# A change to a kernel

A Trainium2 kernel in Tile. Each change is traced through the code before it is run; then its result is given, and at the end why.

## The inputs

From the reference program:

~~~python
D_MODEL = 1024
BATCH = 1
SEQ = 256
DEPTH = 1
RET_HEADS = 4
RET_HEAD_DIM = D_MODEL // 2 // RET_HEADS
RET_WIDTH = RET_HEADS * RET_HEAD_DIM
RET_CHUNK = 128
DN_HEADS = 4
DN_HEAD_DIM = D_MODEL // 2 // DN_HEADS
DN_WIDTH = DN_HEADS * DN_HEAD_DIM
DN_CHUNK = 64
CONV_WIDTH = 4
ROPE_THETA = 10000.0
N_GROUPS = 4
EXPERTS_PER_GROUP = 8
N_EXPERTS = N_GROUPS * EXPERTS_PER_GROUP
TOP_K = 2
D_EXPERT = D_MODEL // 2
N_MOD = 6
NORM_EPS = 1e-6
IN_COLS = 4 * RET_WIDTH + 4 * DN_WIDTH + 2 * DN_HEADS
N_MIXERS = 4
EPS = 1e-6
POOL_WINDOWS = (2, 4, 8, 16)
POOL_GROUP = D_MODEL // len(POOL_WINDOWS)
S5_GROUP = 16
S5_GROUPS = D_MODEL // S5_GROUP
S5_STATE = 64
S5_DT_MIN = 1e-3
S5_DT_MAX = 1e-1
LRU_WIDTH = D_MODEL
LRU_BLOCKS = 4
LRU_BLOCK = LRU_WIDTH // LRU_BLOCKS
LRU_CONV = 4
LRU_C = 8.0
SB_HEADS = 16
SB_HEAD_DIM = D_MODEL // SB_HEADS
SB_Q_BLOCK = 128
FFN_HIDDEN = 2816
FFN_CONV = 3
_drawn_inputs = setup_inputs
def setup_inputs(seed=0):
    out = dict(first_inputs(seed))
    for name, value in second_inputs(seed + 1).items():
        if name != "x":
            out[name + "_2"] = value
    return out
def setup_inputs(seed=0):
    import zlib
    import numpy as np
    out = dict(_drawn_inputs(seed))
    spreads = {}
    factors = {'norm1_w': 3.449,
     'dn_norm_w': 4.595,
     'norm2_w': 3.37,
     'b_group': 23.52,
     'b_expert': 4.678,
     'final_norm_w': 102.77,
     'norm_mix_g_2': 74.585,
     'norm_ffn_g_2': 17.694,
     'pool_b_2': 123.33,
     'ffn_conv_b_2': 34.54}
    for name, (base, spread) in spreads.items():
        noise = np.random.default_rng([zlib.crc32(name.encode()), seed]).standard_normal(out[name].shape)
        drawn = base * np.exp(spread * noise) if base else spread * noise
        out[name] = __import__('jax').numpy.asarray(drawn.astype(out[name].dtype))
    for name, factor in factors.items():
        out[name] = (out[name] * factor).astype(out[name].dtype)
    return out
~~~

## The kernel

This version passes the check below. Parts that the changes do not touch are left out, as marked.

~~~python
import math
from contextlib import ExitStack
import numpy as np
import concourse.bass as bass
import concourse.tile as tile
from concourse import mybir
F32 = mybir.dt.float32
F32R = mybir.dt.float32r
I32 = mybir.dt.int32
U32 = mybir.dt.uint32
AF = mybir.ActivationFunctionType
ALU = mybir.AluOpType
# ... lines 13 to 15 left out
D = 1024
T = 256
NE = 32
SLOTS = 64
DE = 512
FH = 2816
DH = 128
EPS = 1e-6
# ... lines 24 to 30 left out
NSPLIT = 4
# ... lines 32 to 36 left out
NFS = 4
# ... lines 38 to 44 left out
ADA = {'L1': 's4 s5', 'L2': 'e4', 'L3': 's6', 'L4': 'e5', 'L5': 's7 e6', 'E': 'e7', 'F': 's10', 'G': 'e10', 'J': 's11', 'K': 'e11'}
# ... lines 46 to 49 left out
NPOOL = (0, 1)
SCRATCH = 1024
def _consts():
# ... lines 53 to 55 left out
    a["ident"] = np.eye(128, dtype=f)
    a["ones"] = np.ones((128, 128), f)
    a["ustrict"] = (j[:, None] < j[None, :]).astype(f)
    a["iota"] = np.broadcast_to(np.arange(65, dtype=f), (128, 65))
    a["eps"] = np.full((128, 1), EPS, f)
    inv = (f(10000.0) ** (-np.arange(0, DH, 2, dtype=f) / f(DH))).astype(f)
# ... lines 62 to 80 left out
    p_["dec"] = (dec * DH ** -0.5).astype(f).reshape(128, -1)
    band = np.zeros((128, 4, 3, 128))
    for g, w in enumerate(WINDOWS):
        s, t = np.arange(T)[:, None], np.arange(T)[None, :]
        b = ((s <= t) & (s > t - w)) / np.minimum(t + 1, w) - (s == t)
        band[:, g, 0] = b[:128, :128]
        band[:, g, 1] = b[:128, 128:]
        band[:, g, 2] = b[128:, 128:]
    p_["band"] = band.astype(f).reshape(128, -1)
    def pack(d):
        off, cols, n = {}, [], 0
        for k, v in d.items():
            off[k] = (n, n + v.shape[1])
            cols.append(np.ascontiguousarray(v, dtype=f))
            n += v.shape[1]
        return np.ascontiguousarray(np.concatenate(cols, 1)), off
# ... lines 97 to 103 stand in the diff
    SM_OFF[_k] = (_n, _n + _w)
    _n += _w
NSM = _n
def layout(inp):
    f = np.float32
    g = {k: np.asarray(v) for k, v in inp.items()}
    def colT(v):
        return np.ascontiguousarray(v.reshape(-1, 128).T)
    def tiles(w, n):
        k = w.shape[0] // 128
        return np.ascontiguousarray(w.reshape(k, 128, w.shape[1] // n, n).transpose(2, 1, 0, 3))
    def rep(v):
        return np.broadcast_to(np.asarray(v).reshape(1, -1), (128, v.size))
    o = {}
    o["x"] = np.ascontiguousarray(g["x"][0])
    o["pos"] = np.ascontiguousarray(g["positions"][0].reshape(2, 128).T)
    sm = {}
    sm["cT"] = colT(g["c"][0])
    sm["n1T"] = colT(g["norm1_w"][0])
    sm["n2T"] = colT(g["norm2_w"][0])
    sm["badaT"] = colT(g["b_ada"][0])
    sm["convw"] = g["conv_w"][0].T.reshape(12, 128, 4).transpose(1, 0, 2).reshape(128, 48)
    sm["alog"] = rep(np.concatenate([g["a_log"][0]] * 2))
    sm["dt"] = rep(np.concatenate([g["dt_bias"][0]] * 2))
    sm["dnw"] = rep(g["dn_norm_w"][0])
    sm["bge"] = rep(np.concatenate([g["b_group"][0], np.full(4, -NEG, f), g["b_expert"][0]]))
# ... lines 130 to 139 stand in the diff
    ab = np.zeros((D, 32), f)
    ab[:, :8] = w_in[:, 4096:]
    o["wab"] = np.ascontiguousarray(ab.reshape(8, 128, 32).transpose(1, 0, 2))
    wr = np.zeros((D, 64), f)
    wr[:, :4] = g["w_group"][0]
    wr[:, 8:40] = g["w_expert"][0]
    o["wr"] = np.ascontiguousarray(wr.reshape(8, 128, 64).transpose(1, 0, 2))
    o["w_out"] = tiles(g["w_out"][0], 512)
    o["w1"] = np.ascontiguousarray(g["w1"][0].reshape(NE, 8, 128, DE).transpose(0, 2, 1, 3))
    o["w3"] = np.ascontiguousarray(g["w3"][0].reshape(NE, 8, 128, DE).transpose(0, 2, 1, 3))
    o["w2"] = np.ascontiguousarray(g["w2"][0].reshape(NE, 4, 128, D).transpose(0, 2, 1, 3))
    o["pool_w"] = np.ascontiguousarray(g["pool_w_2"][0].reshape(4, 2, 128, 256).transpose(2, 0, 1, 3))
    fw = g["ffn_w_in_2"][0].reshape(8, 128, 2, 11, 256).transpose(3, 1, 0, 2, 4)
    o["ffn_w_in"] = np.ascontiguousarray(fw.reshape(11, 128, 8, 512))
    fo = g["ffn_w_out_2"][0].reshape(22, 128, D).transpose(1, 0, 2)
    o["ffn_w_out"] = np.ascontiguousarray(fo)
    o["ca"], o["cf"], o["cp"], o["cd"] = CA, CF, CP, CD
    return o
def build(ctx, tc, io, out, dbg=None):
    nc = tc.nc
    V, S, G, PE = nc.vector, nc.scalar, nc.gpsimd, nc.tensor
    per = ctx.enter_context(tc.tile_pool(name="per", bufs=1))
    rings = {q: ctx.enter_context(tc.tile_pool(name="ring" + q, bufs=RING_A)) for q in "ef"}
    rings["h"] = ctx.enter_context(tc.tile_pool(name="ringh", bufs=1))
    slots = []
    pp = ctx.enter_context(tc.tile_pool(name="pp", bufs=4, space=PSUM))
    ptag = ["pa"]
    def bank(tag=None):
        return pp.tile([128, 512], F32, name="ps", tag=tag or ptag[0])
    def wload(src, k, n, q=None):
        if q is None:
            q = slots.pop(0)
            slots.append(q)
# ... lines 173 to 176 left out
    def copy(dst, src):
        _alt[0] ^= 1
        if _alt[0]:
            V.tensor_copy(dst, src)
        else:
            S.activation(dst, src, AF.Copy)
    def affine(dst, src, a, b):
# ... lines 184 to 186 left out
        else:
            S.activation(dst, src, AF.Identity, scale=a, bias=b)
    def dump(name, ap):
        if dbg is not None and name in dbg:
            nc.gpsimd.dma_start(dbg[name], ap)
    sm = per.tile([128, NSM], F32, name="sm")
    nc.sync.dma_start(sm, io["small"])
    ca = per.tile([128, CA.shape[1]], F32, name="ca")
    def smv(k):
        a, b = SM_OFF[k]
        return sm[:, a:b]
    def cav(k):
        a, b = CA_OFF[k]
        return ca[:, a:b]
    ident = cav("ident")
    eps = cav("eps")
    x1 = per.tile([128, 2, D], F32, name="x1")
    g2b = per.tile([128, D], F32, name="g2b")
# ... lines 205 to 208 left out
    def rinv(dst, ss, dim):
        S.activation(dst, ss, AF.Sqrt, scale=1.0 / dim, bias=eps)
        V.reciprocal(dst, dst)
    def rsqrt(v, scale, bias):
        V.tensor_scalar(v, v, scale, bias, op0=ALU.mult, op1=ALU.add)
        G.tensor_tensor(v, v, mhalf.to_broadcast(list(v.shape)), op=ALU.pow)
    front = ExitStack()
    fl = front.enter_context(tc.tile_pool(name="frontl", bufs=1, side="right"))
# ... lines 217 to 220 left out
    def ft(shape, name, bufs=None, tag=None, dtype=F32):
        return fp.tile(shape, dtype, name=name, tag=tag or name, **({"bufs": bufs} if bufs else {}))
# ... lines 223 to 226 left out
    def t2(shape, name):
        if ptag[0] == "pa":
            return dp.tile(shape, F32, name=name, tag="t2a", bufs=N2)
        return fp.tile(shape, F32, name=name, tag="t2b", bufs=N2B)
    def split(pool, src, shape, nm, bufs, eng=None, tag=None, heng=None):
        hi = pool.tile(shape, F32R, name=nm + "h", tag=(tag or nm) + "h", bufs=bufs)
        lo = pool.tile(shape, F32R, name=nm + "l", tag=(tag or nm) + "l", bufs=bufs)
        if heng is None:
            S.activation(hi, src, AF.Copy)
        else:
            heng.tensor_copy(hi, src)
        (eng or V).tensor_tensor(lo, src, hi.bitcast(F32), op=ALU.subtract)
        return hi, lo
    def mm3(ps, ah, al, bh, bl, first, last):
        for n, (a, b) in enumerate(((ah, bh), (ah, bl), (al, bh))):
            PE.matmul(ps, lhsT=a, rhs=b, start=first and n == 0, stop=last and n == 2)
# ... lines 243 to 252 left out
    small = {"ca": (ca, io["ca"]), "pos": (pos, io["pos"]), "x": (x1, io["x"].rearrange("(t p) d -> p t d", p=128)),
             "wab": (wab, io["wab"]), "cf": (cf, io["cf"]), "wr": (wr, io["wr"]), "dec": (dect, io["cd"])}
    pairs = [(p, nm, g) for p in range(NE // 2) for nm in ("w1", "w3", "w2") for g in range(2)]
    wt = {}
    def expert_dma(key, room, pieces):
        p, nm, g = key
        k = 4 if nm == "w2" else 8
        wt[key] = room.rearrange("p a n -> p (a n)").rearrange("p (a n) -> p a n", a=k)
        for c in range(0, k, k // pieces):
            nc.sync.dma_start(wt[key][:, c:c + k // pieces], io[nm][2 * p + g][:, c:c + k // pieces])
    def loads(names):
        for i in names.split():
            if i in small:
                nc.sync.dma_start(*small[i])
            elif i[0] == "X":
                room = rings[i[1]].tile([128, 8, 512], F32, name="wt", tag="wt")
                expert_dma(pairs[len(slots)], room, 1)
                slots.append([i[1], room])
            else:
# ... lines 272 to 274 left out
                if part:
                    if n not in d:
                        d[n] = rings[i[-1]].tile([128, 8, 512], F32, name="wt", tag="wt")
                    k = slice(int(part[0]), int(part[1]))
                    nc.sync.dma_start(d[n][:, k], io[src][n][:, k])
                else:
                    d[n] = wload(io[src][n], 8, 512, i[-1])
    loads(LOADS)
    ea = ft([128, 2, 4], "ea")
    S.activation(ea, smv("alog").rearrange("p (t h) -> p t h", t=2), AF.Exp)
    silc = ft([128, 8], "silc")
    S.activation(silc, smv("cT"), AF.Silu)
    srep = fl.tile([128, 8, 32], F32, name="srep")
    G.memset(srep, 0.0)
    V.tensor_copy(srep[:, :, 0], silc)
    mhalf = ft([128, 1], "mhalf")
    G.memset(mhalf, -0.5)
    g1b = fl.tile([128, D], F32, name="g1b")
    modTf = modT.rearrange("p a b -> p (a b)")
    def ada_steps(j, rows, side):
        w = w_ada.pop(j)
        acc = fl.tile([128, 512], F32, name="acc", tag="acc", bufs=NACC)
        if rows:
            G.tensor_tensor(acc.rearrange("p (b c) -> p b c", b=4), ident[:, None, :].to_broadcast([128, 4, 128]),
                            smv("badaT")[:, 4 * j:4 * j + 4, None].to_broadcast([128, 4, 128]), op=ALU.mult)
        if j in ADA_ACT:
            for k in range(8):
                S.activation(w[:, k, :], w[:, k, :], AF.Copy, scale=silc[:, k:k + 1])
                if k % 2:
                    G.tensor_tensor(w[:, k, :], w[:, k, :], w[:, k - 1, :], op=ALU.add)
                    if k > 1:
                        G.tensor_tensor(w[:, k, :] if k < 7 or rows else acc, w[:, k, :], w[:, k - 2, :], op=ALU.add)
                    if k == 7 and rows:
                        G.tensor_tensor(acc, acc, w[:, k, :], op=ALU.add)
                yield
        elif side:
            for k in range(8):
                c = silc[:, k:k + 1]
                if k == 0 and not rows:
# ... lines 314 to 317 left out
        else:
            ps = bank("pa")
            for kk in range(2):
                for q in range(4):
                    PE.matmul(ps[32 * q:32 * q + 32, :], lhsT=srep[:, 2 * q + kk, :], rhs=w[:, 2 * q + kk, :],
# ... lines 323 to 330 left out
    def ada_sum(j, rows=False):
        for _ in ada_steps(j, rows, False):
            pass
    def ada_cols(j):
        acc = sums.pop(j)
        ps = bank("pa")
        if j in SIDE.values():
# ... lines 338 to 340 left out
            col = ps.rearrange("p (b c) -> p b c", c=64)[:, 0:4, 0]
        else:
# ... lines 343 to 345 left out
            col = ps[:, 0:4]
# ... lines 347 to 349 left out
        ps = bank("pa")
        PE.matmul(ps, lhsT=cav("ones"), rhs=acc, start=True, stop=True)
# ... lines 352 to 365 left out
        V.tensor_scalar(n, n, MAGIC, MAGIC, op0=ALU.add, op1=ALU.subtract)
# ... lines 367 to 376 left out
    sr = trig(0.0)
    cr = trig(0.25)
    S.activation(rsn[:, :, 1, :], sr, AF.Sin)
    for hf in range(2):
# ... lines 381 to 407 left out
    for i in range(2):
# ... lines 409 to 414 left out
        hi, lo = hs_[i]
        for k2 in range(2):
            ps = bank().rearrange("p (k t) -> p k t", k=2)
            for k in range(2):
                for t in range(2):
                    kk = 4 * i + 2 * k2 + k
                    PE.transpose(ps[:, k, 128 * t:128 * t + 128], xn[t][:, 128 * kk:128 * kk + 128], ident)
            for k in range(2):
                kk = 4 * i + 2 * k2 + k
# ... lines 424 to 431 left out
        for m in range(4) if KPOOL else ():
            wh, wl = split(fl, w_in[5][:, 4 * i:4 * i + 4, 128 * m:128 * m + 128], [128, 4, 128], "w", NFS,
# ... lines 434 to 436 left out
    def transposed(dst, src, a, b):
        for k2 in range(4):
# ... lines 439 to 442 left out
            for k in range(2):
                kk = 2 * k2 + k
# ... lines 445 to 459 left out
    def conv_silu(w, off, ps=None, first=()):
        first = list(first)
        if ps is None:
            ps = [bank("pb").rearrange("p (i t) -> p i t", i=2) for m in range(2)]
            for m in range(4):
                for k4 in range(2):
                    wh, wl = first.pop(0) if first else next(w)
# ... lines 467 to 476 left out
        for m in range(4):
            c = 4 * (off + m)
            for tap in range(3):
                sh = 3 - tap
# ... lines 481 to 486 left out
        ps = bank().rearrange("p (h c) -> p h c", h=4)
# ... lines 488 to 493 left out
        ps = bank()
# ... lines 495 to 509 left out
    for kk in range(2):
# ... lines 511 to 522 left out
    V.tensor_scalar(beta, beta, 1.0, None, op0=ALU.add)
# ... lines 524 to 530 left out
    V.tensor_scalar(z1, na, 2.0, None, op0=ALU.add)
    V.reciprocal(z1, z1)
    V.tensor_tensor(z1, z1, na, op=ALU.mult)
    z2 = ft([128, 2, 4], "z2")
    V.tensor_tensor(z2, z1, z1, op=ALU.mult)
# ... lines 536 to 539 left out
    V.scalar_tensor_tensor(lnu, lnu, 1.0, z1, op0=ALU.add, op1=ALU.mult)
    V.tensor_scalar(lnu, lnu, 2.0, None, op0=ALU.mult)
    V.scalar_tensor_tensor(xa, xa, 0.0, lnu, op0=ALU.max, op1=ALU.add)
# ... lines 543 to 558 left out
        ps = bank().rearrange("p (h c) -> p h c", h=4)
        PE.matmul(ps, lhsT=cav("ones"), rhs=gm, start=True, stop=True)
# ... lines 561 to 571 left out
    V.tensor_tensor(ak, ak, beta, op=ALU.mult)
# ... lines 573 to 586 left out
        ps = b4()
# ... lines 588 to 592 left out
    ps = to_nat(yk, 0)
# ... lines 594 to 606 left out
        ps = [sixteen() for t in range(2)]
# ... lines 608 to 625 left out
    ps = [bank().rearrange("p (h c) -> p h c", c=32) for t in range(2)]
# ... lines 627 to 635 left out
    ps = [bank().rearrange("p (h c) -> p h c", c=32) for t in range(2)]
# ... lines 637 to 645 left out
    ps = [bank().rearrange("p (h c) -> p h c", c=64) for t in range(2)]
# ... lines 647 to 653 left out
    ps = [bank().rearrange("p (h c) -> p h c", c=64) for t in range(2)]
# ... lines 655 to 659 left out
    ps = [bank().rearrange("p (h c) -> p h c", c=64) for t in range(2)]
# ... lines 661 to 671 left out
    G.tensor_tensor(vk, beta, rk, op=ALU.mult)
    vb = t4([128, 2, 4, DH], "vb")
    for t in range(2):
        ps = to_nat(yv, t)
        V.tensor_tensor(vb[:, t], ps, vk[:, t, :, None].to_broadcast([128, 4, DH]), op=ALU.mult)
    ada("E")
    ps = b4()
# ... lines 679 to 682 left out
    ps = b4()
# ... lines 684 to 689 left out
    ps = b4()
# ... lines 691 to 695 left out
    ps = b4()
# ... lines 697 to 709 left out
        ps = b4()
        for h in range(4):
            PE.matmul(ps[:, h, :], lhsT=ts(yq, h, t), rhs=ts(yk, h, t), start=True, stop=True)
        at = t2([128, 4, 128], "gm")
# ... lines 714 to 720 left out
    ps = b4()
    for h in range(4):
        PE.matmul(ps[:, h, :], lhsT=atT[:, 0, h, :], rhs=u0[:, h, :], start=True, stop=True)
    V.tensor_tensor(dno[:, 0], ps, rq[:, 0, :, None].to_broadcast([128, 4, DH]), op=ALU.mult)
    ps = b4()
# ... lines 726 to 728 left out
    V.tensor_tensor(oi, ps, qe[:, :, None].to_broadcast([128, 4, DH]), op=ALU.mult)
    ps = b4()
    for h in range(4):
        PE.matmul(ps[:, h, :], lhsT=atT[:, 1, h, :], rhs=v1[:, h, :], start=True, stop=True)
    V.tensor_tensor(dno[:, 1], ps, rq[:, 1, :, None].to_broadcast([128, 4, DH]), op=ALU.mult)
# ... lines 734 to 740 left out
    def nat_mm(w, xp, evac, at=None, halfway=None):
        ps = [bank("pb"), bank("pb")]
# ... lines 743 to 745 left out
        for k in range(8):
            if k == 4 and halfway:
                halfway()
            wh, wl = split(fl, w[:, k, :], [128, 512], "w", NFS, G if k in NPOOL else V)
            for t in range(2):
                if t and at == "o1" and k > 7 - NLATE:
                    late.append((k, wh, wl))
                else:
                    mm3(ps[t], xp(0, k, t), xp(1, k, t), wh, wl, k == 0, k == 7)
# ... lines 755 to 757 left out
        for t in range(2):
            for k, wh, wl in late if t else ():
                mm3(ps[t], xp(0, k, t), xp(1, k, t), wh, wl, k == 0, k == 7)
# ... lines 761 to 765 left out
    def rot_proj(j, nm):
        rT = l4([128, 4, T], nm)
        def ev(t, ps):
# ... lines 769 to 771 left out
            for a in range(2):
                V.tensor_tensor(r2[:, :, a, :], pv[:, :, 1 - a, :],
                                rsn[:, t, a, None, :].to_broadcast([128, 4, 64]), op=ALU.mult)
            V.tensor_tensor(r.rearrange("p h a c -> p h (a c)"), ps.rearrange("p (h c) -> p h c", h=4),
                            rcs[:, t].rearrange("p a c -> p (a c)")[:, None, :].to_broadcast([128, 4, 128]), op=ALU.mult)
            V.tensor_tensor(r, r, r2, op=ALU.add)
            p2 = bank("pa").rearrange("p (h c) -> p h c", h=4)
            for h in range(4):
                PE.transpose(p2[:, h, :], r[:, h].rearrange("p a c -> p (a c)"), ident)
            copy(rT[:, :, 128 * t:128 * t + 128], p2)
# ... lines 782 to 789 left out
    proj_nat(2, lambda t, ps: copy(rv[:, t].rearrange("p h c -> p (h c)"), ps))
# ... lines 791 to 793 left out
    for h in range(4):
        ps = bank("pa")
# ... lines 796 to 800 left out
    for t in range(2):
        ps = b4()
# ... lines 803 to 808 left out
        copy(reto[:, t], ps)
    dump("reto", reto)
    def headnorm(o, nm):
        sq = ft([128, 2, 4], nm)
        junk = t2([128, 512], "junk")
        for t in range(2):
            for h in range(4):
                S.activation(junk[:, 128 * h:128 * h + 128], o[:, t, h, :], AF.Square, accum_out=sq[:, t, h:h + 1])
        rsqrt(sq.rearrange("p t h -> p (t h)"), 1.0 / DH, EPS)
        return sq
    def gated(j, o, sq, w):
        def ev(t, ps):
            sg = t2([128, 4, DH], "sg")
            S.activation(sg, ps.rearrange("p (h c) -> p h c", h=4), AF.Silu)
            if w is not None:
                G.tensor_tensor(sg, sg, w[:, None, :].to_broadcast([128, 4, DH]), op=ALU.mult)
            V.tensor_tensor(o[:, t], o[:, t], sq[:, t, :, None].to_broadcast([128, 4, DH]), op=ALU.mult)
# ... lines 826 to 829 left out
    mix.append(gated(7, dno, headnorm(dno, "dsq"), smv("dnw")))
# ... lines 831 to 833 left out
    V.scalar_tensor_tensor(A2, modT[:, 4, :], 1.0, smv("n2T"), op0=ALU.add, op1=ALU.mult)
    B2 = modT[:, 3, :]
    wrB = t2([128, 8, 64], "wrB")
    G.tensor_tensor(wrB, wr, B2[:, :, None].to_broadcast([128, 8, 64]), op=ALU.mult)
    wrA = wr
    G.tensor_tensor(wrA, wr, A2[:, :, None].to_broadcast([128, 8, 64]), op=ALU.mult)
# ... lines 840 to 842 left out
    PE.matmul(psb_[:, :40], lhsT=cav("ones"), rhs=wrs[:, :40], start=True, stop=True)
    rbias = per.tile([128, 40], F32, name="rbias")
    V.tensor_tensor(rbias, psb_[:, :40], smv("bge"), op=ALU.add)
    ptag[0] = "pa"
    mh, ml = [], []
    for i in range(2):
        mh.append(fl.tile([128, 4, T], F32R, name="mh", tag="hh", bufs=2))
        ml.append(fl.tile([128, 4, T], F32R, name="ml", tag="hl", bufs=2))
        for t in range(2):
            ps = b4()
            for h in range(4):
                PE.transpose(ps[:, h, :], mix[i][:, t, 128 * h:128 * h + 128], ident)
            tc_ = slice(128 * t, 128 * t + 128)
            S.activation(mh[i][:, :, tc_], ps, AF.Copy)
            V.tensor_tensor(ml[i][:, :, tc_], ps, mh[i].bitcast(F32)[:, :, tc_], op=ALU.subtract)
# ... lines 858 to 864 left out
    for half in range(2):
        def ev(t, ps):
            tmp = fl.tile([128, 512], F32, name="xo", tag="xo", bufs=1)
            c = slice(512 * half, 512 * half + 512)
            V.tensor_tensor(tmp, ps, g1b[:, c], op=ALU.mult)
            V.tensor_tensor(x1[:, t, c], x1[:, t, c], tmp, op=ALU.add)
            S.activation(ps, x1[:, t, c], AF.Square, accum_out=ss2[:, t, half:half + 1])
            if half:
                logits(half, t)
        def logits(half, t):
            pt = b4()
            for k in range(4):
                PE.transpose(pt[:, k, :], x1[:, t, 512 * half + 128 * k:512 * half + 128 * k + 128], ident)
            xt = fl.tile([128, 4, 128], F32, name="xt", tag="acc", bufs=NACC)
            copy(xt, pt)
            if not half:
                psl.append(bank("pb"))
# ... lines 882 to 884 left out
    dump("x1", x1)
# ... lines 886 to 888 left out
    for (t, c), ps in res.items():
        PE.matmul(ps, lhsT=ident, rhs=x1[:, t, 512 * c:512 * c + 512], start=True, stop=False)
    xg = x1.rearrange("p t d -> p (t d)").rearrange("p (k s) -> p k s", k=8)
    tlws = ExitStack()
    tail_w = {}
    def load_tail():
        ringd.close()
        rings["c"] = ctx.enter_context(tc.tile_pool(name="ringc", bufs=RING_C, reuse_waits="tile"))
        slots[:] = [s for s in slots if s[0] in "efh"] + [["c", None] for i in range(RING_C)]
        tail_w["split"] = ctx.enter_context(tc.tile_pool(name="ffnw", bufs=1, reuse_waits="tile"))
        tlw = tlws.enter_context(tc.tile_pool(name="tailw", bufs=1, reuse_waits="tile"))
        def tw(shape, name):
            return tlw.tile(shape, F32, name=name)
# ... lines 902 to 916 stand in the diff
        return mp.tile(shape, dtype, name=name, tag=tag or name, **({"bufs": bufs} if bufs else {}))
    xh = mt([128, 2, D], "xh", dtype=F32R)
    xl = mt([128, 2, D], "xl", dtype=F32R)
    for t in range(2):
        V.tensor_tensor(ss2[:, t, 0:1], ss2[:, t, 0:1], ss2[:, t, 1:2], op=ALU.add)
    rinv(ss2[:, :, 0], ss2[:, :, 0], D)
    for t in range(2):
        S.activation(xh[:, t, :], x1[:, t, :], AF.Copy, scale=ss2[:, t, 0:1])
    hand = ExitStack()
    hand.enter_context(tc.manual_schedule(engines={ENG.DVE}))
    scratch, used = mt([128, 512], "router", tag="Yl"), [0]
    def sr(shape, name, dtype=F32):
        n = int(np.prod(shape[1:]))
        v = scratch[:, used[0]:used[0] + n]
        used[0] += n
        if dtype != F32:
            v = v.bitcast(dtype)
        return v.rearrange("p (a b) -> p a b", a=shape[1]) if len(shape) > 2 else v
    lg = sr([128, 2, 40], "lg")
# ... lines 936 to 938 left out
    io32 = cav("iota")[:, 0:32]
    mx = sr([128, 2, 8], "mx")
    gi = sr([128, 2, 8], "gi", dtype=U32)
    nmx = sr([128, 2], "nmx")
    pz = sr([128, 2], "pz")
    ge = sr([128, 2, 4], "ge")
# ... lines 945 to 948 left out
    for t in range(2):
        S.activation(ge[:, t, :], lg[:, t, 0:4], AF.Exp, bias=nmx[:, t:t + 1], accum_out=pz[:, t:t + 1])
    ohg = sr([128, 2, 4], "ohg")
    V.tensor_tensor(ohg, cav("iota")[:, None, 0:4].to_broadcast([128, 2, 4]), gi[:, :, 0:1].to_broadcast([128, 2, 4]),
                    op=ALU.not_equal)
    em = sr([128, 2, 32], "em")
    V.scalar_tensor_tensor(em.rearrange("p t (g e) -> p t g e", g=4), ohg[:, :, :, None].to_broadcast([128, 2, 4, 8]), -NEG,
                           lg[:, :, 8:40].rearrange("p t (g e) -> p t g e", g=4), op0=ALU.mult, op1=ALU.add)
    emx = sr([128, 2, 8], "emx")
    ei = sr([128, 2, 8], "ei", dtype=U32)
# ... lines 959 to 961 left out
    enm = sr([128, 2], "enm")
    V.tensor_scalar(enm, emx[:, :, 0], -1.0, None, op0=ALU.mult)
    ee = sr([128, 2, 8], "ee")
    ez = sr([128, 2], "ez")
    for t in range(2):
        S.activation(ee[:, t, :], emx[:, t, :], AF.Exp, bias=enm[:, t:t + 1], accum_out=ez[:, t:t + 1])
    oh = [sr([128, 2, 32], f"oh{i}") for i in range(2)]
    for i in range(2):
        V.tensor_tensor(oh[i], io32[:, None, :].to_broadcast([128, 2, 32]),
                        ei[:, :, i:i + 1].to_broadcast([128, 2, 32]), op=ALU.is_equal)
    M = sr([128, 2, 32], "M")
    V.tensor_tensor(M, oh[0], oh[1], op=ALU.add)
    psk = bank("pa")
    PE.matmul(psk[:, 0:32], lhsT=cav("ustrict"), rhs=M[:, 0, :], start=True, stop=True)
    PE.matmul(psk[:, 32:64], lhsT=cav("ustrict"), rhs=M[:, 1, :], start=True, stop=False)
    PE.matmul(psk[:, 32:64], lhsT=cav("ones"), rhs=M[:, 0, :], start=False, stop=True)
    psn = bank("pa")
    for t in range(2):
        PE.matmul(psn[:, 0:32], lhsT=cav("ones"), rhs=M[:, t, :], start=t == 0, stop=t == 1)
    V.scalar_tensor_tensor(ranks, psk[:, 0:64].rearrange("p (t e) -> p t e", t=2), 1.0, M, op0=ALU.add, op1=ALU.mult)
    def hits(q):
        OH = mt([128, 2, 4, SLOTS], "OH", dtype=F32R)
        V.tensor_tensor(OH, cav("iota")[:, None, None, 1:65].to_broadcast([128, 2, 4, SLOTS]),
                        ranks[:, :, 4 * q:4 * q + 4, None].to_broadcast([128, 2, 4, SLOTS]), op=ALU.is_equal)
        return OH
    OH = hits(0)
    big = sr([128, 1], "bigc")
    V.tensor_reduce(big, psn[:, 0:32], axis=AX.X, op=ALU.max)
    bigi = sr([128, 1], "bigi", dtype=I32)
    V.tensor_copy(bigi, big)
    for t in range(2):
        V.scalar_tensor_tensor(xl[:, t, :], x1[:, t, :], ss2[:, t, 0:1], xh.bitcast(F32)[:, t, :], op0=ALU.mult, op1=ALU.subtract)
    pg = sr([128, 2], "pg")
    V.reciprocal(pg, pz)
    V.reciprocal(ez, ez)
    pe = sr([128, 2, 2], "pe")
    V.tensor_tensor(pe, ee[:, :, 0:2], ez[:, :, None].to_broadcast([128, 2, 2]), op=ALU.mult)
    psum_ = sr([128, 2], "psum_")
    V.tensor_tensor(psum_, pe[:, :, 0], pe[:, :, 1], op=ALU.add)
    V.reciprocal(psum_, psum_)
    V.tensor_tensor(psum_, psum_, pg, op=ALU.mult)
    V.tensor_tensor(pe, pe, psum_[:, :, None].to_broadcast([128, 2, 2]), op=ALU.mult)
    for i in range(2):
        V.tensor_tensor(oh[i], oh[i], pe[:, :, i:i + 1].to_broadcast([128, 2, 32]), op=ALU.mult)
    V.tensor_tensor(gates, oh[0], oh[1], op=ALU.add)
# ... lines 1007 to 1009 left out
    def overflow():
            nmax = nc.values_load(bigi[0:1, 0:1], min_val=0, max_val=T)
            with tc.If(nmax > SLOTS):
                def h2T(k):
                    return xg[:, k, :]
                for k in range(8):
                    ps = bank()
                    for t in range(2):
                        for x in (xh, xl):
                            PE.matmul(ps[:, 128 * t:128 * t + 128], lhsT=x.bitcast(F32)[:, t, 128 * k:128 * k + 128], rhs=ident,
                                      start=x is xh, stop=x is xl)
                    affine(h2T(k), ps[:, :T], A2[:, k:k + 1], B2[:, k:k + 1])
                gov = mt([128, 2, NE], "gov")
                V.tensor_scalar(gov, ranks, float(SLOTS), None, op0=ALU.is_gt)
                V.tensor_tensor(gov, gov, gates, op=ALU.mult)
                with tc.For_i(0, NE, 1) as e:
                    gcol = sr([128, 2], "gcol")
                    V.tensor_copy(gcol, gov[:, :, bass.ds(e, 1)].rearrange("p t o -> p (t o)"))
                    for f in range(4):
# ... lines 1029 to 1035 stand in the diff
                        hs = mt([128, T], "hs", tag="Yh")
                        S.activation(hs, hps[0][:, :T], AF.Silu)
# ... lines 1038 to 1044 stand in the diff
                                PE.matmul(py, lhsT=hs[:, 128 * t:128 * t + 128], rhs=w2b, start=True, stop=True)
                                ty = mt([128, 512], "ty", tag="hidT")
                                V.scalar_tensor_tensor(ty, py, gcol[:, t:t + 1], g2b[:, cs], op0=ALU.mult, op1=ALU.mult)
                                PE.matmul(res[t, c], lhsT=ident, rhs=ty, start=False, stop=False)
                gather(0, OH)
    def gather(q, OH):
        for d4 in range(0, 8, 2 if q else 8):
            dn = range(d4, d4 + (2 if q else 8))
            ps = {d: bank("pa").rearrange("p (d s) -> p d s", d=2) for d in dn[::2]}
            for x in (xh, xl):
                for t, d in [(t, d) for t in range(2) for d in dn] if x is xh else [(t, d) for d in dn for t in range(2)]:
                    PE.matmul(ps[d - d % 2][:, d % 2, :], lhsT=x[:, t, 128 * d:128 * d + 128],
# ... lines 1057 to 1059 left out
    def slot_rows(p, OH):
        pt = bank("pa")
        oh = [OH.bitcast(F32)[:, t, 2 * (p % 2):2 * (p % 2) + 2].rearrange("p g s -> p (g s)") for t in range(2)]
        for t in range(2):
            PE.transpose(pt[:, 128 * t:128 * t + 128], oh[t], ident)
        for t in range(2):
            PE.matmul(pt[:, T:T + 2], lhsT=oh[t], rhs=gates[:, t, 2 * p:2 * p + 2], start=t == 0, stop=t == 1)
        oT = mt([128, T], "oT", bufs=2, dtype=F32R)
        copy(oT, pt[:, :T])
        gs = mt([128, 1], "gs", bufs=2)
# ... lines 1070 to 1074 left out
            for y in Y:
                PE.matmul(res[t, c], lhsT=oT[:, 128 * t:128 * t + 128], rhs=y, start=False, stop=False)
    slots[:] = [[q, None] for q in SLOTS_MOE] + slots
    def slot():
        s = slots.pop(0)
        slots.append(s)
        if s[1] is None:
            s[1] = rings[s[0]].tile([128, 8, 512], F32, name="wt", tag="wt")
        return s[1]
    last = NE // 2 - 1
    order = ExitStack()
    order.enter_context(tc.manual_schedule(engines={ENG.PE, ENG.SP}))
# ... lines 1087 to 1093 stand in the diff
        for nm in ("w1", "w3", "w2"):
            if p == NE // 2 - 1:
                k = 4 if nm == "w2" else 8
                for g in range(2):
                    wt[p, nm, g] = slot().rearrange("p a n -> p (a n)").rearrange("p (a n) -> p a n", a=k)
                for c in range(0, k, k // 4):
                    for g in range(2):
                        nc.sync.dma_start(wt[p, nm, g][:, c:c + k // 4], io[nm][2 * p + g][:, c:c + k // 4])
                continue
            for g in range(2):
                if (p, nm, g) not in wt:
                    expert_dma((p, nm, g), slot(), PIECES if pairs.index((p, nm, g)) in FINE else 1)
        if p == NE // 2 - 1:
            nc.sync.dma_start(tail_w["pw"], io["pool_w"])
            nc.sync.dma_start(tail_w["cp"], io["cp"])
        ph = []
        for nm in ("w1", "w3"):
            ps = bank("pa")
            for k in range(8):
                for g in range(2):
# ... lines 1114 to 1125 stand in the diff
        hidT = mt([128, 4, 128], "hidT")
        copy(hidT, ps)
        if p % 2 and p < last:
            OH = hits(p // 2 + 1)
            gather(p // 2 + 1, OH)
        if p < last:
            nxt = slot_rows(p + 1, OH)
        py = [bank("pa"), bank("pa")]
        for i in range(8):
            c, f = (i % 2, i // 2) if p == NE // 2 - 1 else (i // 4, i % 4)
            for g in range(2):
                PE.matmul(py[c][64 * g:64 * g + 64, :], lhsT=hidT[:, f, 64 * g:64 * g + 64],
                          rhs=wt[p, "w2", g][:, f, 512 * c:512 * c + 512], start=f == 0, stop=f == 3)
        Y = []
        for c in range(2):
            g2c = g2b[:, 512 * c:512 * c + 512]
            if p == last:
                Y.append(mt([128, 512], "Yf", tag="Yh" if c == 0 else "Yl"))
# ... lines 1144 to 1146 left out
            yh, yl = (mt([128, 512], "Y" + i, dtype=F32R) for i in "hl")
            S.activation(yh, py[c], AF.Copy)
            V.tensor_tensor(yl, py[c], yh.bitcast(F32), op=ALU.subtract)
# ... lines 1150 to 1154 left out
    S.activation(sqw, hid[:, 0:1], AF.Square)
    S.activation(sqw, sqw, AF.Sqrt)
    moe.close()
    slots[:] = [q for q, t in slots]
    tl = ctx.enter_context(tc.tile_pool(name="tail", bufs=1, side="right", reuse_waits="tile"))
    def tt(shape, name, bufs=None, tag=None, dtype=F32):
        return tl.tile(shape, dtype, name=name, tag=tag or name, **({"bufs": bufs} if bufs else {}))
    cp, pw, fwb, pbb = (tail_w[k] for k in ("cp", "pw", "fwb", "pbb"))
    band = cp.rearrange("p (g b c) -> p g b c", g=4, b=3)
    ffng = smv("ffngT")
    junk = tt([128, 512], "junk")
    sq = [tail_w["split"].tile([128, 512], F32R, name="sq", tag="wh", bufs=NSPLIT) for i in range(4)]
    s3 = tt([128, 2, 2], "s3")
    s4 = tt([128, 2, 2], "s4")
    s5 = tt([128, 2, 2], "s5")
# ... lines 1170 to 1177 stand in the diff
        S.activation(sq[2 * t], res[t, c], AF.Square, accum_out=s3[:, t, c:c + 1])
        V.tensor_tensor(v3[:, t, cs], res[t, c], fwb[:, cs], op=ALU.mult)
# ... lines 1180 to 1187 stand in the diff
        else:
            S.activation(sq[1], v3[:, t, cs], AF.Square, accum_out=s4[:, t, c:c + 1])
        if c:
            r3, r4 = s3[:, t, 0:1], s4[:, t, 0:1]
            V.tensor_tensor(r3, r3, s3[:, t, 1:2], op=ALU.add)
            V.scalar_tensor_tensor(r4, r3, EPS, r4, op0=ALU.mult, op1=ALU.add)
            V.tensor_scalar(r4, r4, 1.0 / D, EPS * EPS, op0=ALU.mult, op1=ALU.add)
            S.activation(s4[:, t, 1:2], s4[:, t, 1:2], AF.Sqrt, scale=1.0 / D, bias=r4)
            V.reciprocal(s4[:, t, 1:2], s4[:, t, 1:2])
            rinv(r3, r3, D)
    for t in range(2):
        for c in range(2):
            PE.matmul(res[t, c], lhsT=oT.bitcast(F32)[:, 128 * t:128 * t + 128], rhs=Y[c], start=False, stop=True)
            stats(t, c)
    ps4 = [[bank("pb") for hf in range(2)] for t in range(2)]
    zs = tt([128, 2, D], "zs")
    for t in range(2):
        tc_ = slice(128 * t, 128 * t + 128)
        for hf in range(2):
            ps = bank("pa")
            for k in range(4):
                dd = 4 * hf + k
# ... lines 1210 to 1223 stand in the diff
            for g in (2 * hf, 2 * hf + 1):
                for s_ in range(t + 1):
                    PE.matmul(ps[:, 256 * (g % 2):256 * (g % 2) + 256], lhsT=band[:, g, t + s_, :],
# ... lines 1227 to 1264 stand in the diff
    ptag[0] = "pa"
# ... lines 1266 to 1290 stand in the diff
        for f in range(n):
            fi = 4 * q + f
            hh, hl = hid_parts.pop(fi)
            wh, wl = split(tail_w["split"], w[:, f, :], [128, D], "w", NSPLIT, G)
            for t in range(2):
                tc_ = slice(128 * t, 128 * t + 128)
                for c in range(2):
                    cc = slice(512 * c, 512 * c + 512)
                    mm3(po[t][c], hh[:, tc_], hl[:, tc_], wh[:, cc], wl[:, cc], fi == 0, fi == 21)
    for j in range(11):
        up(j)
        if j >= 2 and j % 2 == 0:
            down(j // 2 - 1)
    down(5)
    for t in range(2):
        for c in range(2):
            xs = x1[:, t, 512 * c:512 * c + 512]
# ... lines 1308 to 1310 left out
def kernel(**inputs):
# ... lines 1312 to 1315 left out
    io = {k[3:]: nc.dram_tensor(k, a.shape, mybir.dt.from_np(a.dtype), kind="ExternalInput").ap() for k, a in arrays.items()}
    out = nc.dram_tensor("out_0", (T, D), F32, kind="ExternalOutput").ap()
    with tile.TileContext(nc) as tc, ExitStack() as ctx:
        build(ctx, tc, io, out)
    r = run_bass_kernel_spmd(nc, [arrays], core_ids=[0])
    return r.results[0]["out_0"].reshape(1, T, D)
~~~

## The check

Each version is built for the chip and then run in the instruction-level simulator with its race detector on. The run must end, and the outputs must be finite and agree with the reference within bounds. A version can fail by a data race, a semaphore race, a deadlock, NaN or inf, wrong values, a read of memory that it has not written, or a refusal by the build. The simulator fills memory that was never written with NaN and refuses most reads of bytes that still belong to an earlier tile. Tile gives a tile its slot at its first write; tiles of one tag take their slots in the order in which the code first writes them, while other ready work may be reordered; a deadlock over slots is found when the kernel is built. The race detector takes semaphore waits and drains, with what follows from them, as order. Queue order serves between TensorE's matmuls and transposes, except in the row-tile case below; on another engine it does not order a compute instruction's write after an earlier compute instruction's read, whatever the distance. It also counts as data races, when nothing orders them, two engines on one PSUM bank and 32-partition quadrant, reads included; two matmuls from different row tiles of one tiling mode into one bank and quadrant; and two Pool instructions in which different Q7 cores both read or both write the same 16 partitions, the cores being counted from each operand's start partition. A wait on an engine's compute instruction covers its earlier compute instructions. Most reads of SBUF or PSUM bytes last written under another tensor's name are refused, padding included.

## Change 1, to the kernel above

~~~diff
--- before.py
+++ after.py
@@ -97,7 +97,7 @@
     return pack(a), pack(f_), p_["band"], p_["dec"]
 (CA, CA_OFF), (CF, CF_OFF), CP, CD = _consts()
 SMALL = [("cT", 8), ("n1T", 8), ("n2T", 8), ("badaT", 48), ("convw", 48), ("alog", 8), ("dt", 8), ("dnw", 128),
-         ("bge", 40), ("fnT", 8), ("mixgT", 8), ("ffngT", 8), ("fconvw", 132), ("fconvb", 44)]
+         ("bge", 40), ("fnT", 8), ("mixgT", 8), ("ffngT", 8), ("pbT", 8), ("psT", 8), ("fconvw", 132), ("fconvb", 44)]
 SM_OFF = {}
 _n = 0
 for _k, _w in SMALL:
@@ -130,10 +130,11 @@
     sm["fnT"] = colT(g["final_norm_w"])
     sm["mixgT"] = colT(g["norm_mix_g_2"][0])
     sm["ffngT"] = colT(g["norm_ffn_g_2"][0])
+    sm["pbT"] = colT(g["pool_b_2"][0])
+    sm["psT"] = colT(g["pool_scale_2"][0])
     sm["fconvw"] = g["ffn_conv_w_2"][0].T.reshape(44, 128, 3).transpose(1, 0, 2).reshape(128, 132)
     sm["fconvb"] = colT(g["ffn_conv_b_2"][0])
     o["small"] = np.ascontiguousarray(np.concatenate([sm[k] for k, _ in SMALL], 1).astype(f, copy=False))
-    o["rows"] = np.ascontiguousarray(np.stack([g["final_norm_w"], g["pool_b_2"][0], g["pool_scale_2"][0]]).reshape(1, -1))
     o["w_ada"] = tiles(g["w_ada"][0], 512)
     w_in = g["w_in"][0]
     o["w_in"] = tiles(np.ascontiguousarray(w_in[:, :4096]), 512)
@@ -902,15 +903,19 @@
         cp = tw([128, CP.shape[1]], "cp")
         pw = tw([128, 4, 2, 256], "pw")
         rows = tw([128, 3, D], "rows")
-        rf = rows.rearrange("p i d -> p (i d)")
-        nc.sync.dma_start(rf[0:1, :], io["rows"])
-        V.tensor_tensor(rows[0:1, 1, :], rows[0:1, 1, :], rows[0:1, 2, :], op=ALU.mult)
-        for i in range(6):
-            ps = bank("pa")
-            PE.matmul(ps, lhsT=cav("ones")[0:1, :], rhs=rf[0:1, 512 * i:512 * i + 512], start=True, stop=True)
-            copy(rf[:, 512 * i:512 * i + 512], ps)
         fwb, psb = rows[:, 0, :], rows[:, 2, :]
-        tail_w.update(cp=cp, pw=pw, fwb=fwb, pbb=rows[:, 1, :], psb=psb)
+        tail_w.update(cp=cp, pw=pw, rows=rows, fwb=fwb, pbb=rows[:, 1, :], psb=psb, pool=tlw)
+    def tail_rows():
+        bp = tail_w["pool"].tile([128, 8], F32, name="bp", tag="bp")
+        V.tensor_tensor(bp, smv("pbT"), smv("psT"), op=ALU.mult)
+        for i, col in enumerate((smv("fnT"), bp, smv("psT"))):
+            for hf in range(2):
+                dg = tail_w["pool"].tile([128, 4, 128], F32, name="dg", tag="dg", bufs=2)
+                G.tensor_tensor(dg, ident[:, None, :].to_broadcast([128, 4, 128]),
+                                col[:, 4 * hf:4 * hf + 4, None].to_broadcast([128, 4, 128]), op=ALU.mult)
+                ps = bank("pa")
+                PE.matmul(ps, lhsT=cav("ones"), rhs=dg.rearrange("p b c -> p (b c)"), start=True, stop=True)
+                copy(tail_w["rows"][:, i, 512 * hf:512 * hf + 512], ps)
     moe = ExitStack()
     mp = moe.enter_context(tc.tile_pool(name="moe", bufs=1, side="right", reuse_waits="tile"))
     def mt(shape, name, bufs=None, tag=None, dtype=F32):
@@ -1029,7 +1034,7 @@
                         hps = [bank(), bank()]
                         for i, nm in enumerate(("w1", "w3")):
                             for k4 in range(0, 8, 4):
-                                wb = mt([128, 4, 128], "wb", tag="hid")
+                                wb = mt([128, 4, 128], "wb", tag="Yl")
                                 nc.sync.dma_start(wb, io[nm][bass.ds(e, 1), :, k4:k4 + 4, 128 * f:128 * f + 128].rearrange("o p k n -> (o p) k n"))
                                 for k in range(k4, k4 + 4):
                                     PE.matmul(hps[i][:, :T], lhsT=wb[:, k - k4, :], rhs=h2T(k), start=k == 0, stop=k == 7)
@@ -1038,7 +1043,7 @@
                         V.tensor_tensor(hs, hs, hps[1][:, :T], op=ALU.mult)
                         for c in range(2):
                             cs = slice(512 * c, 512 * c + 512)
-                            w2b = mt([128, 512], "wb", tag="hid")
+                            w2b = mt([128, 512], "wb", tag="Yl")
                             nc.sync.dma_start(w2b, io["w2"][bass.ds(e, 1), :, f, cs].rearrange("o p n -> (o p) n"))
                             for t in range(2):
                                 py = bank()
@@ -1087,7 +1092,6 @@
     for key in pairs[8:11]:
         expert_dma(key, slot(), 1)
     gather(0, OH)
-    overflow()
     for p in range(NE // 2):
         if p == 12:
             load_tail()
@@ -1114,12 +1118,17 @@
                     PE.matmul(ps[64 * g:64 * g + 64, :], lhsT=xg[:, k, 128 * (p % 2) + 64 * g:128 * (p % 2) + 64 * g + 64], rhs=wt[p, nm, g][:, k, :],
                               start=k == 0, stop=k == 7)
             ph.append(ps)
+            if nm == "w1":
+                hid = mt([128, DE], "hid")
+                S.activation(hid, ps, AF.Silu)
+                if not p:
+                    overflow()
         oT, gs = slot_rows(0, OH) if not p else nxt
-        hid = mt([128, DE], "hid")
-        S.activation(hid, ph[0], AF.Silu)
         V.scalar_tensor_tensor(hid, ph[1], gs, hid, op0=ALU.mult, op1=ALU.mult)
         if p:
             scatter(*prev, 1)
+        if p == 13:
+            tail_rows()
         ps = b4()
         for f in range(4):
             PE.transpose(ps[:, f, :], hid[:, 128 * f:128 * f + 128], ident)
@@ -1170,8 +1179,6 @@
     v3 = tt([128, 2, D], "v3")
     xT = tt([128, 8, T], "dT")
     mf, psb = smv("mixgT"), tail_w["psb"]
-    for g in range(4):
-        G.tensor_tensor(pw[:, g], pw[:, g], psb[:, None, 256 * g:256 * g + 256].to_broadcast([128, 2, 256]), op=ALU.mult)
     def stats(t, c):
         cs = slice(512 * c, 512 * c + 512)
         tc_ = slice(128 * t, 128 * t + 128)
@@ -1180,8 +1187,12 @@
         ps = bank("pa").rearrange("p (h c) -> p h c", h=4)
         for d in range(4):
             PE.transpose(ps[:, d, :], v3[:, t, 512 * c + 128 * d:512 * c + 128 * d + 128], ident)
-        V.tensor_tensor(xT[:, 4 * c:4 * c + 4, tc_], ps, mf[:, 4 * c:4 * c + 4, None].to_broadcast([128, 4, 128]),
-                        op=ALU.mult)
+        if t:
+            for d in range(4):
+                S.activation(xT[:, 4 * c + d, tc_], ps[:, d, :], AF.Copy, scale=mf[:, 4 * c + d:4 * c + d + 1])
+        else:
+            V.tensor_tensor(xT[:, 4 * c:4 * c + 4, tc_], ps, mf[:, 4 * c:4 * c + 4, None].to_broadcast([128, 4, 128]),
+                            op=ALU.mult)
         if c and t:
             V.scalar_tensor_tensor(sq[3], v3[:, t, cs], 1.0, v3[:, t, cs], op0=ALU.mult, op1=ALU.mult,
                                    accum_out=s4[:, t, c:c + 1])
@@ -1210,14 +1221,15 @@
                 PE.matmul(ps[:, 256 * (k // 2):256 * (k // 2) + 256], lhsT=xT[:, dd, tc_], rhs=pw[:, dd // 2, dd % 2, :],
                           start=k % 2 == 0, stop=k % 2 == 1)
             cs = slice(512 * hf, 512 * hf + 512)
-            if hf:
-                V.tensor_scalar(zs[:, t, cs], ps, s4[:, t, 1:2], None, op0=ALU.mult)
-            else:
-                S.activation(zs[:, t, cs], ps, AF.Copy, scale=s4[:, t, 1:2])
+            V.scalar_tensor_tensor(zs[:, t, cs], ps, s4[:, t, 1:2], psb[:, cs], op0=ALU.mult, op1=ALU.mult)
     for t in range(2):
         V.scalar_tensor_tensor(x1[:, t, :], v3[:, t, :], s3[:, t, 0:1], pbb, op0=ALU.mult, op1=ALU.add)
     pre = []
     w0 = wload(io["ffn_w_in"][0], 8, 512)
+    def pre_split(i, vg):
+        c = 256 * vg + 128 * i
+        pre.append(split(tail_w["split"], w0[:, :, c:c + 128], [128, 8, 128], "w", NSPLIT))
+    pre_split(0, 0)
     for t in range(2):
         for hf in range(2):
             ps = ps4[t][hf]
@@ -1227,38 +1239,43 @@
                               rhs=zs[:, s_, 256 * g:256 * g + 256], start=s_ == 0, stop=s_ == t)
             cs = slice(512 * hf, 512 * hf + 512)
             V.tensor_tensor(x1[:, t, cs], x1[:, t, cs], ps, op=ALU.add)
-            S.activation(junk, x1[:, t, cs], AF.Square, accum_out=s5[:, t, hf:hf + 1])
-        r5 = s5[:, t, 1:2]
-        V.tensor_scalar(s5[:, t, 0:1], s5[:, t, 0:1], 1.0 / D, EPS, op0=ALU.mult, op1=ALU.add)
-        S.activation(r5, r5, AF.Sqrt, scale=1.0 / D, bias=s5[:, t, 0:1])
-        V.reciprocal(r5, r5)
-        for hf in range(2):
-            cs = slice(512 * hf, 512 * hf + 512)
-            V.tensor_scalar(v3[:, t, cs], x1[:, t, cs], r5, None, op0=ALU.mult)
     dump("x4", x1)
-    for i in range(2):
-        for vg in range(2):
-            c = 256 * vg + 128 * i
-            pre.append(split(tail_w["split"], w0[:, :, c:c + 128], [128, 8, 128], "w", NSPLIT))
-    gh, gl = [], []
     tlws.close()
     ffp = ExitStack()
     ff = ffp.enter_context(tc.tile_pool(name="ffn", bufs=1, side="right", reuse_waits="tile"))
-    for k2 in range(4):
-        ps = bank("pa").rearrange("p (k t) -> p k t", k=2)
+    def rows_T(x, hi, lo):
+        for k2 in range(4):
+            ps = bank("pa").rearrange("p (k t) -> p k t", k=2)
+            for t in range(2):
+                for k in range(2):
+                    PE.transpose(ps[:, k, 128 * t:128 * t + 128], x[:, t, 128 * (2 * k2 + k):128 * (2 * k2 + k) + 128], ident)
+            for k in range(2):
+                kk = 2 * k2 + k
+                S.activation(hi[:, kk, :], ps[:, k, :], AF.Copy, scale=ffng[:, kk:kk + 1])
+            for k in range(2):
+                kk = 2 * k2 + k
+                V.scalar_tensor_tensor(lo[:, kk, :], ps[:, k, :], ffng[:, kk:kk + 1], hi.bitcast(F32)[:, kk, :],
+                                       op0=ALU.mult, op1=ALU.subtract)
+    gh, gl = (ff.tile([128, 8, T], F32R, name="g" + c, tag="g" + c) for c in "hl")
+    gh0, gl0 = tt([128, 8, T], "gh0", tag="dT", dtype=F32R), tt([128, 8, T], "gl0", tag="zs", dtype=F32R)
+    rows_T(x1, gh0, gl0)
+    for i, vg in ((0, 1), (1, 0), (1, 1)):
+        pre_split(i, vg)
+    r5 = ff.tile([128, T], F32, name="r5", tag="r5")
+    def norm_row():
+        psr = bank("pa")
         for t in range(2):
-            for k in range(2):
-                PE.transpose(ps[:, k, 128 * t:128 * t + 128], v3[:, t, 128 * (2 * k2 + k):128 * (2 * k2 + k) + 128], ident)
-        h = ff.tile([128, 2, T], F32R, name="gh", tag="gh", bufs=4)
-        l = ff.tile([128, 2, T], F32R, name="gl", tag="gl", bufs=4)
-        for k in range(2):
-            g = ffng[:, 2 * k2 + k:2 * k2 + k + 1]
-            S.activation(h[:, k, :], ps[:, k, :], AF.Copy, scale=g)
-        for k in range(2):
-            g = ffng[:, 2 * k2 + k:2 * k2 + k + 1]
-            V.scalar_tensor_tensor(l[:, k, :], ps[:, k, :], g, h.bitcast(F32)[:, k, :], op0=ALU.mult, op1=ALU.subtract)
-            gh.append(h[:, k, :])
-            gl.append(l[:, k, :])
+            for hf in range(2):
+                S.activation(junk, x1[:, t, 512 * hf:512 * hf + 512], AF.Square, accum_out=s5[:, t, hf:hf + 1])
+            r = s5[:, t, 1:2]
+            V.tensor_scalar(s5[:, t, 0:1], s5[:, t, 0:1], 1.0 / D, EPS, op0=ALU.mult, op1=ALU.add)
+            S.activation(r, r, AF.Sqrt, scale=1.0 / D, bias=s5[:, t, 0:1])
+            V.reciprocal(r, r)
+            dg = ff.tile([128, 128], F32, name="dg", tag="dg", bufs=2)
+            V.tensor_scalar(dg, ident, r, None, op0=ALU.mult)
+            PE.matmul(psr[:, 128 * t:128 * t + 128], lhsT=cav("ones"), rhs=dg, start=True, stop=True)
+            V.tensor_scalar(v3[:, t], x1[:, t], r, None, op0=ALU.mult)
+        S.activation(r5, psr[:, :T], AF.Copy)
     cw, cb = smv("fconvw"), smv("fconvb")
     ptag[0] = "pb"
     po = [[bank() for c in range(2)] for t in range(2)]
@@ -1266,25 +1283,38 @@
     hid_parts = {}
     def up(j):
         w = wload(io["ffn_w_in"][j], 8, 512) if j else None
-        for i in range(2):
-            ys = []
-            for vg in range(2):
-                m = 22 * vg + 2 * j + i
-                c = 256 * vg + 128 * i
-                wh, wl = split(tail_w["split"], w[:, :, c:c + 128], [128, 8, 128], "w", NSPLIT) if j else pre.pop(0)
-                ps = bank()
-                for k in range(8):
-                    mm3(ps[:, :T], wh[:, k, :], wl[:, k, :], gh[k], gl[k], k == 0, k == 7)
-                y = ff.tile([128, T], F32, name="yf", tag="yf", bufs=4)
-                S.activation(y, ps[:, :T], AF.Identity, scale=cw[:, 3 * m + 2:3 * m + 3], bias=cb[:, m:m + 1])
-                for tap in range(2):
-                    sh = 2 - tap
-                    V.scalar_tensor_tensor(y[:, sh:], ps[:, :T - sh], cw[:, 3 * m + tap:3 * m + tap + 1], y[:, sh:],
-                                           op0=ALU.mult, op1=ALU.add)
-                ys.append(y)
-            S.activation(ys[1], ys[1], AF.Silu)
-            G.tensor_tensor(ys[0], ys[0], ys[1], op=ALU.mult)
-            hid_parts[2 * j + i] = split(ff, ys[0], [128, T], "hf", 8)
+        def product(i, vg):
+            c = 256 * vg + 128 * i
+            wh, wl = split(tail_w["split"], w[:, :, c:c + 128], [128, 8, 128], "w", NSPLIT) if j else pre.pop(0)
+            ps = bank()
+            for k in range(8):
+                h, l = (gh, gl) if j else (gh0, gl0)
+                mm3(ps[:, :T], wh[:, k, :], wl[:, k, :], h[:, k, :], l[:, k, :], k == 0, k == 7)
+            return ps
+        tiles = [(i, vg) for i in range(2) for vg in range(2)]
+        ahead = [product(*m) for m in tiles[:0 if j else 2]]
+        if not j:
+            norm_row()
+        ys = []
+        for i, vg in tiles:
+            m = 22 * vg + 2 * j + i
+            ps = ahead.pop(0) if ahead else product(i, vg)
+            if not j:
+                V.tensor_tensor(ps[:, :T], ps[:, :T], r5, op=ALU.mult)
+                if i and not vg:
+                    rows_T(v3, gh, gl)
+            y = ff.tile([128, T], F32, name="yf", tag="yf", bufs=4)
+            S.activation(y, ps[:, :T], AF.Identity, scale=cw[:, 3 * m + 2:3 * m + 3], bias=cb[:, m:m + 1])
+            for tap in range(2):
+                sh = 2 - tap
+                V.scalar_tensor_tensor(y[:, sh:], ps[:, :T - sh], cw[:, 3 * m + tap:3 * m + tap + 1], y[:, sh:],
+                                       op0=ALU.mult, op1=ALU.add)
+            ys.append(y)
+            if vg:
+                S.activation(ys[1], ys[1], AF.Silu)
+                G.tensor_tensor(ys[0], ys[0], ys[1], op=ALU.mult)
+                hid_parts[2 * j + i] = split(ff, ys[0], [128, T], "hf", 8)
+                ys = []
     def down(q):
         n = min(4, 22 - 4 * q)
         w = wload(io["ffn_w_out"][:, 4 * q:4 * q + n, :], n, D)
~~~

### Trace

**1. Hunks in order.**
- `SMALL`/`layout`: `pbT` and `psT` are added (16 columns of `sm`), and `io["rows"]` is removed.
- `load_tail`: the DMA and the ones-row matmuls into `rows` go away. `tail_rows` is new, with tags `bp` (32 B) and `dg` (2 × 2048 B) in `tailw`, `pa` banks, and writes to `rows`.
- `overflow`: `wb` and `w2b` move from tag `hid` to tag `Yl`.
- Main loop: `overflow()` moves from before the loop into p = 0, after the w1 product. `hid` is first written there. `tail_rows()` runs at p = 13.
- Tail: the scaling of `pw` goes away. `xT` for t = 1 is written by ScalarE. `zs` is multiplied by `psb`. `pre_split(0, 0)` comes earlier.
- FFN front: `rows_T` writes `gh0`/`gl0` (tags `dT`, `zs`) and later `gh`/`gl`. `norm_row` makes `r5`. `up(0)` scales the PSUM product by `r5`.

**2. Small columns.** `SM_OFF` is built from `SMALL`, and `layout` concatenates `[sm[k] for k, _ in SMALL]`. `colT` of 1024 values gives [128, 8], matching the width 8 of both new entries. `per.tile([128, NSM])` grows by 64 B per partition. Both names are filled before the concatenation.

**3. `tail_rows`.** The diagonal `dg[p, b, c] = ident[p, c] * col[p, b]`, summed over partitions by `ones`, gives `col[c, b]` on every row at column 128b + c. That is the flat vector in the order that `colT` packs. `i = 0` yields fwb, `i = 1` yields b·scale, and `i = 2` yields scale, as `fwb`, `pbb` and `psb` expect. Six trips use two `dg` slots, and each slot is freed by its matmul. GpSimd touches only SBUF (`ident`, `sm`, `bp`, `dg`). `load_tail` runs at p = 12 and `tail_rows` at p = 13, so `tail_w["pool"]` exists. The 4128 B of growth in `tailw` cannot be totalled, because the ring sizes are left out.

**4. Moved `overflow`, xg.** At p = 0 the w1 product has read `xg`, then the If block may overwrite it through `h2T(k)`, then `gather(0, OH)` inside the block rebuilds it before the w3 product. `hid` is written before the block and read after it by `V.scalar_tensor_tensor(hid, ph[1], gs, hid, ...)`. Had the block's staging tiles kept tag `hid`, they would have waited on a live `hid`. The new tag is meant to avoid that, so the question is who holds `Yl`.

**5. Who owns tag `Yl`?** `mp` is opened with `bufs=1`, and `mt` passes `bufs` only if it is given. Users of the tag in code order:
- `scratch, used = mt([128, 512], "router", tag="Yl"), [0]`, the first and the holder of the single slot;
- `wb = mt([128, 4, 128], "wb", tag="Yl")` and `w2b = mt([128, 512], "wb", tag="Yl")`, with no `bufs`;
- `yl` of each pair, first written after the hidden product.

All are 2048 B, so size is no issue. One slot exists, so `wb` can be given it only when every accessor of `router` is done.

**6. Which accessors of `router` remain when `wb` is first written?** `sr` cuts views out of `scratch`. Summing the cuts:
- lg 80, mx 16, gi 16, nmx 2, pz 2, ge 8, ohg 8: 132
- em 64, emx 16, ei 16, enm 2, ee 16, ez 2: 248
- two oh of 64, M 64, big 1, bigi 1: 442
- pg 2, pe 4, psum_ 2: 450

The unseen lines may add a little to this. Most of these views are last read before the block: `gates` and `ranks` take the results, and `bigi` is read by `values_load` at its head.

Inside the block, however, stands `gcol = sr([128, 2], "gcol")`, columns 450 to 451 of the same scratch. It is written by `V.tensor_copy(gcol, gov[...])` at the top of each expert trip.

**7. First expert trip by hand.** With f = 0:
- `gcol` is written into the router slot.
- `nc.sync.dma_start(wb, io[nm]...)` is the first write of `wb` and asks for the `Yl` slot.
- The hps matmuls read `wb`, `hs` is formed, and `w2b` is loaded, again under `Yl`.
- `PE.matmul(py, lhsT=hs..., rhs=w2b)` runs.
- `V.scalar_tensor_tensor(ty, py, gcol[:, t:t + 1], g2b[:, cs], ...)` reads `gcol`, hence `router`.

The release of `router` depends on that last instruction. It needs `py`, which needs `w2b` and `hs`, and `hs` needs `wb`. `wb` needs the release of `router`. The cycle closes within one trip. Reordering cannot help, since each edge is a data dependence or the slot itself. In the version before, `wb` took tag `hid`, whose other tile was first written only after the block, and `router` was not asked to leave.

**8. Could something break the cycle?** A second `Yl` slot would, but no printed `mt` call for that tag passes `bufs`. A rebinding of `scratch` in the three lines left out before `overflow` (1007 to 1009) would also do so. None is shown, and the verdict rests on the printed binding. A false runtime condition does not help either, because the block's slots are assigned at build time.

**9. Remaining places.**
- `zs`: `scalar_tensor_tensor` has one PSUM input, `ps`, plus SBUF `psb`, which is legal. The factor `psb` sits on output columns in both versions, so the value is the same.
- `gh0` reuses `dT` (8 × 256 fp32, the size of `xT`) after the pool matmuls. `gl0` reuses `zs` (2 × 1024) after the band matmuls. Neither old tile is read later.
- `up(0)`: the row scaling by 1/rms commutes with the product over channels. `r5[:, t]` broadcasts it along tokens, and it is applied before the convolution taps.
- PSUM in `up(0)`: the four `pb` banks are left for `po`, first written in `down(0)`. The two `ahead` banks plus `psr` make three of the four `pa` banks. Later `rows_T` cycles `pa` while one product is held.
- `pre` holds four pairs against `NSPLIT = 4`, and the `sq` tiles under `wh` end with the statistics.

**10. Weighing.** The slot cycle over `Yl` is certain on every schedule and is met when the kernel is built, before any value is computed. The one reservation is the unseen lines before `overflow`. The space growth of `tailw` is another risk, and it is unproven. The forecast is a deadlock over slots: `wb` waits for `router`, whose last reader, through `gcol`, waits for `wb`.

Verdict before the run: it deadlocks (chance of passing: 8 in 100).

### Result

The version deadlocked.

~~~text
DeadlockException: Deadlock detected!
Tile wb_2533 (needed by I-2534, InstDMACopy from kernel.py::1038) is waiting for a slot of tag 'Yl' of pool 'moe' (bufs=1); all of that tag's slots are held by router_2334.
If the tiles on a line above must be live at the same time, raise bufs= for their tag or give some of them another tag.
  line 1348, in kernel: with tile.TileContext(nc) as tc, ExitStack() as ctx:
~~~

## Trying a fix

Step 7 found it: `wb_2533`, first written by DMA I-2534, needs the single `Yl` slot (`bufs=1`) of pool `moe`, held by `router_2334`, whose view `gcol` is read later. A repair must take `gcol` out of `scratch`; tag `gs` has two slots for such a small column.

~~~diff
--- before.py
+++ after.py
@@ -1029,5 +1029,5 @@
                 V.tensor_tensor(gov, gov, gates, op=ALU.mult)
                 with tc.For_i(0, NE, 1) as e:
-                    gcol = sr([128, 2], "gcol")
+                    gcol = mt([128, 2], "gcol", bufs=2, tag="gs")
                     V.tensor_copy(gcol, gov[:, :, bass.ds(e, 1)].rearrange("p t o -> p (t o)"))
                     for f in range(4):
~~~

Every printed access to `router` now precedes the block, `values_load` of `bigi` included, so `wb` can take `Yl`. `gcol` takes one `gs` slot before the first `gs`, and ends in the block. Its 8 B should fit the tile's 32 B padding, so no space is likely added. A left-out reader of `scratch`, or a fault hidden behind this one, such as space in `tailw`, remains the risk. Chance of passing: 72 in 100.

The patched version passed the check.

The run confirms that `gcol` was the cycle's last hold on `router`; the patched version was built and simulated, not run on a chip. The patch cures the fault and gives up no part of the change; `gcol` only shares the two `gs` slots with later tiles. A pass shows the block's values only if an expert exceeds `SLOTS`, which is not printed. No other printed view needs mending. Moving `gcol` was not the only repair, as "must" has it: a second `Yl` slot, or another tag for `wb` and `w2b` that no live tile holds, would also break this cycle where space allows.

## Why change 1 failed

Tile releases a slot after the last access to the tile in it, and an access through a view such as `gcol` counts as one to the whole scratch. A new tile of a one-slot tag must therefore not feed any access of the old tile. Before the change, `tag="hid"` on `wb` and `w2b` asked nothing of the scratch, so a late read of `gcol` did no harm.

On a chip. The build stops while the instructions are being ordered, so no program exists and nothing reaches a chip.

The trace in hindsight. The forecast was right. Step 7 decided it, on step 6's finding that `gcol` is a live view of `router`. The recount holds: 132, 248, 442 and 450 columns, so `gcol` takes columns 450 and 451 if the left-out lines cut no more; `tailw` grows by 32 + 4096 = 4128 B.

Step 5 is incomplete: "Users of the tag in code order" omits the last pair's `Yf`, which takes `"Yl"` for c = 1. It is also 2048 B and written later, so the cycle stands. Step 9's "broadcasts it along tokens" is misworded: `r5` repeats each token's factor on every partition and varies along the tokens, which is what the scaling needs.

Step 8 left open whether lines left out before `overflow` rebind `scratch`; the message and the pass after moving `gcol` alone close that. Step 3's open space total, resting on left-out ring sizes, is settled by the patched version, which keeps those tiles. The trace named no second fault, and the run showed none.

To carry over. When a tile is moved to a tag whose slots are all held, list every access to the tiles that hold them, reads and writes through views made inside loops included. At least one of those tiles must have no access that waits for the new tile.
